# Moving one of the four weight differences of each Strassen set from the Vector engine to GpSimd, with its own semaphore

A Trainium2 kernel in raw Bass, reviewed for correctness before it was run.

## The reference

~~~python
import math
import jax, jax.numpy as jnp
from jax import lax
import numpy as np
D_MODEL = 4096
BATCH = 1
SEQ = 256
DEPTH = 1
MIX_WIDTH = D_MODEL
BRANCH_WIDTH = MIX_WIDTH // 4
HEAD_DIM = 128
N_FOX_HEADS = BRANCH_WIDTH // HEAD_DIM
N_SB_HEADS = BRANCH_WIDTH // HEAD_DIM
SSM_GROUP = 16
N_SSM_GROUPS = BRANCH_WIDTH // SSM_GROUP
SSM_STATE = 64
LRU_BLOCKS = 16
LRU_BLOCK = BRANCH_WIDTH // LRU_BLOCKS
CONV_WIDTH = 4
LRU_C = 8.0
Q_BLOCK = 128
RMS_EPS = 1e-6
N_IN = 12 * BRANCH_WIDTH + N_FOX_HEADS
kernel_name = "hybrid_fox_sb_s5_rglru_parallel"
def rmsnorm(x, g):
    xf = x.astype(jnp.float32)
    y = xf * lax.rsqrt(jnp.mean(xf * xf, axis=-1, keepdims=True) + RMS_EPS)
    return (y * g.astype(jnp.float32)).astype(x.dtype)
def _split_heads(t, n_heads):
    b, l, _ = t.shape
    return t.reshape(b, l, n_heads, HEAD_DIM).transpose(0, 2, 1, 3)
def _merge_heads(t):
    b, h, l, d = t.shape
    return t.transpose(0, 2, 1, 3).reshape(b, l, h * d)
def _to_blocks(t):
    b, h, l = t.shape[:3]
    t = t.reshape((b, h, l // Q_BLOCK, Q_BLOCK) + t.shape[3:])
    return jnp.moveaxis(t, 2, 0)
def forgetting_attention(q, k, v, log_f):
    b, h, l, d = q.shape
    nb = l // Q_BLOCK
    cum_f = jnp.cumsum(log_f, axis=-1)
    k_pos = jnp.arange(l)
    scale = d ** -0.5
    def one_block(args):
        q_blk, f_blk, bi = args
        q_pos = bi * Q_BLOCK + jnp.arange(Q_BLOCK)
        s = jnp.einsum('bhqd,bhkd->bhqk', q_blk, k).astype(jnp.float32) * scale
        s = s + f_blk[..., :, None] - cum_f[..., None, :]
        mask = k_pos[None, :] <= q_pos[:, None]
        p = jax.nn.softmax(jnp.where(mask, s, -jnp.inf), axis=-1)
        return jnp.einsum('bhqk,bhkd->bhqd', p.astype(v.dtype), v)
    out = lax.map(one_block, (_to_blocks(q), _to_blocks(cum_f), jnp.arange(nb)))
    return jnp.moveaxis(out, 0, 2).reshape(b, h, l, d)
def stick_breaking_attention(q, k, v):
    b, h, l, d = q.shape
    nb = l // Q_BLOCK
    k_pos = jnp.arange(l)
    scale = d ** -0.5
    def one_block(args):
        q_blk, bi = args
        q_pos = bi * Q_BLOCK + jnp.arange(Q_BLOCK)
        z = jnp.einsum('bhqd,bhkd->bhqk', q_blk, k).astype(jnp.float32) * scale
        mask = k_pos[None, :] < q_pos[:, None]
        log_keep = jnp.where(mask, jax.nn.log_sigmoid(-z), 0.0)
        after = lax.cumsum(log_keep, axis=3, reverse=True) - log_keep
        w = jnp.where(mask, jnp.exp(jax.nn.log_sigmoid(z) + after), 0.0)
        return jnp.einsum('bhqk,bhkd->bhqd', w.astype(v.dtype), v)
    out = lax.map(one_block, (_to_blocks(q), jnp.arange(nb)))
    return jnp.moveaxis(out, 0, 2).reshape(b, h, l, d)
def _linear_scan(a, bx):
    def combine(left, right):
        a_l, b_l = left
        a_r, b_r = right
        return a_r * a_l, a_r * b_l + b_r
    _, hs = lax.associative_scan(combine, (a, bx), axis=1)
    return hs
def s5_mixer(u, a_re, a_im, log_dt, b_re, b_im, c_re, c_im, d_skip, w_glu, b_glu):
    bsz, l, w = u.shape
    uf = u.astype(jnp.float32).reshape(bsz, l, N_SSM_GROUPS, SSM_GROUP)
    dt = jnp.exp(log_dt.astype(jnp.float32))[:, None]
    lam = lax.complex(a_re.astype(jnp.float32), a_im.astype(jnp.float32))
    lam_bar = jnp.exp(lam * dt)
    b_c = lax.complex(b_re.astype(jnp.float32), b_im.astype(jnp.float32))
    b_bar = ((lam_bar - 1.0) / lam)[..., None] * b_c
    bu = jnp.einsum('gph,blgh->blgp', b_bar, uf.astype(jnp.complex64))
    states = _linear_scan(jnp.broadcast_to(lam_bar, bu.shape), bu)
    c_c = lax.complex(c_re.astype(jnp.float32), c_im.astype(jnp.float32))
    y = jnp.einsum('ghp,blgp->blgh', c_c, states).real
    y = y + d_skip.astype(jnp.float32).reshape(N_SSM_GROUPS, SSM_GROUP) * uf
    y = jax.nn.gelu(y.reshape(bsz, l, w))
    y = y * jax.nn.sigmoid(y @ w_glu.astype(jnp.float32) + b_glu.astype(jnp.float32))
    return y.astype(u.dtype)
def rglru_mixer(xb, conv_w, conv_b, w_r, b_r, w_i, b_i, lam):
    bsz, l, w = xb.shape
    xc = lax.conv_general_dilated(
        xb, conv_w[:, None, :], window_strides=(1,), padding=[(CONV_WIDTH - 1, 0)],
        dimension_numbers=('NWC', 'WIO', 'NWC'), feature_group_count=w) + conv_b
    xf = xc.astype(jnp.float32)
    xblk = xf.reshape(bsz, l, LRU_BLOCKS, LRU_BLOCK)
    r = jax.nn.sigmoid(jnp.einsum('blni,nio->blno', xblk, w_r.astype(jnp.float32)).reshape(bsz, l, w)
                       + b_r.astype(jnp.float32))
    i = jax.nn.sigmoid(jnp.einsum('blni,nio->blno', xblk, w_i.astype(jnp.float32)).reshape(bsz, l, w)
                       + b_i.astype(jnp.float32))
    log_a = LRU_C * r * jax.nn.log_sigmoid(lam.astype(jnp.float32))
    a = jnp.exp(log_a)
    bx = jnp.sqrt(-jnp.expm1(2.0 * log_a)) * (i * xf)
    return _linear_scan(a, bx).astype(xb.dtype)
def hybrid_layer(h, g_pre, w_in, b_forget, ssm_a_re, ssm_a_im, ssm_log_dt, ssm_b_re, ssm_b_im,
                 ssm_c_re, ssm_c_im, ssm_d, w_glu, b_glu, conv_w, conv_b, w_rgate, b_rgate,
                 w_igate, b_igate, lru_lambda, w_out, g_post):
    bw = BRANCH_WIDTH
    u = rmsnorm(h, g_pre)
    p = u @ w_in
    sizes = [bw] * 4 + [N_FOX_HEADS] + [bw] * 4 + [bw] * 2 + [bw] * 2
    (fq, fk, fv, fgate, f_logit, sq, sk, sv, sgate,
     su, ssm_gate, lx, lru_gate) = jnp.split(p, np.cumsum(sizes)[:-1].tolist(), axis=-1)
    log_f = jax.nn.log_sigmoid(f_logit.astype(jnp.float32) + b_forget.astype(jnp.float32))
    o_fox = forgetting_attention(_split_heads(fq, N_FOX_HEADS), _split_heads(fk, N_FOX_HEADS),
                                 _split_heads(fv, N_FOX_HEADS), log_f.transpose(0, 2, 1))
    o_fox = _merge_heads(o_fox) * jax.nn.silu(fgate)
    o_sb = stick_breaking_attention(_split_heads(sq, N_SB_HEADS), _split_heads(sk, N_SB_HEADS),
                                    _split_heads(sv, N_SB_HEADS))
    o_sb = _merge_heads(o_sb) * jax.nn.silu(sgate)
    o_ssm = s5_mixer(su, ssm_a_re, ssm_a_im, ssm_log_dt, ssm_b_re, ssm_b_im, ssm_c_re, ssm_c_im,
                     ssm_d, w_glu, b_glu) * jax.nn.silu(ssm_gate)
    o_lru = rglru_mixer(lx, conv_w, conv_b, w_rgate, b_rgate, w_igate, b_igate,
                        lru_lambda) * jax.nn.silu(lru_gate)
    mixed = jnp.concatenate([o_fox, o_sb, o_ssm, o_lru], axis=-1) @ w_out
    return h + rmsnorm(mixed, g_post)
def setup_inputs(seed: int = 0) -> dict:
    key = jax.random.key(seed)
    ks = jax.random.split(key, 24)
    f32 = jnp.float32
    bw, g, pst, hg = BRANCH_WIDTH, N_SSM_GROUPS, SSM_STATE, SSM_GROUP
    nrm = lambda k, shape, s: jax.random.normal(k, shape, f32) * s
    x = jax.random.normal(ks[0], (BATCH, SEQ, D_MODEL), f32)
    g_pre = 1.0 + nrm(ks[1], (DEPTH, D_MODEL), 0.02)
    w_in = nrm(ks[2], (DEPTH, D_MODEL, N_IN), D_MODEL ** -0.5)
    b_forget = jax.random.uniform(ks[3], (DEPTH, N_FOX_HEADS), f32, 1.0, 6.0)
    ssm_a_re = -0.5 + nrm(ks[4], (DEPTH, g, pst), 0.01)
    ssm_a_im = math.pi * jnp.arange(pst, dtype=f32) + nrm(ks[5], (DEPTH, g, pst), 0.01)
    ssm_log_dt = jax.random.uniform(ks[6], (DEPTH, g), f32, math.log(1e-3), math.log(1e-1))
    ssm_b_re = nrm(ks[7], (DEPTH, g, pst, hg), (2 * hg) ** -0.5)
    ssm_b_im = nrm(ks[8], (DEPTH, g, pst, hg), (2 * hg) ** -0.5)
    ssm_c_re = nrm(ks[9], (DEPTH, g, hg, pst), (2 * pst) ** -0.5)
    ssm_c_im = nrm(ks[10], (DEPTH, g, hg, pst), (2 * pst) ** -0.5)
    ssm_d = nrm(ks[11], (DEPTH, bw), 1.0)
    w_glu = nrm(ks[12], (DEPTH, bw, bw), bw ** -0.5)
    b_glu = nrm(ks[13], (DEPTH, bw), 0.02)
    conv_w = nrm(ks[14], (DEPTH, CONV_WIDTH, bw), CONV_WIDTH ** -0.5)
    conv_b = nrm(ks[15], (DEPTH, bw), 0.02)
    w_rgate = nrm(ks[16], (DEPTH, LRU_BLOCKS, LRU_BLOCK, LRU_BLOCK), LRU_BLOCK ** -0.5)
    b_rgate = nrm(ks[17], (DEPTH, bw), 0.1)
    w_igate = nrm(ks[18], (DEPTH, LRU_BLOCKS, LRU_BLOCK, LRU_BLOCK), LRU_BLOCK ** -0.5)
    b_igate = nrm(ks[19], (DEPTH, bw), 0.1)
    a_c = jax.random.uniform(ks[20], (DEPTH, bw), f32, 0.9, 0.999)
    s = a_c ** (1.0 / LRU_C)
    lru_lambda = jnp.log(s) - jnp.log1p(-s)
    w_out = nrm(ks[21], (DEPTH, MIX_WIDTH, D_MODEL), MIX_WIDTH ** -0.5)
    g_post = 1.0 + nrm(ks[22], (DEPTH, D_MODEL), 0.02)
    return {"x": x, "g_pre": g_pre, "w_in": w_in, "b_forget": b_forget,
            "ssm_a_re": ssm_a_re, "ssm_a_im": ssm_a_im, "ssm_log_dt": ssm_log_dt,
            "ssm_b_re": ssm_b_re, "ssm_b_im": ssm_b_im, "ssm_c_re": ssm_c_re, "ssm_c_im": ssm_c_im,
            "ssm_d": ssm_d, "w_glu": w_glu, "b_glu": b_glu, "conv_w": conv_w, "conv_b": conv_b,
            "w_rgate": w_rgate, "b_rgate": b_rgate, "w_igate": w_igate, "b_igate": b_igate,
            "lru_lambda": lru_lambda, "w_out": w_out, "g_post": g_post}
def reference(x, g_pre, w_in, b_forget, ssm_a_re, ssm_a_im, ssm_log_dt, ssm_b_re, ssm_b_im,
              ssm_c_re, ssm_c_im, ssm_d, w_glu, b_glu, conv_w, conv_b, w_rgate, b_rgate,
              w_igate, b_igate, lru_lambda, w_out, g_post):
    h = x
    for layer in range(DEPTH):
        h = hybrid_layer(h, g_pre[layer], w_in[layer], b_forget[layer], ssm_a_re[layer],
                         ssm_a_im[layer], ssm_log_dt[layer], ssm_b_re[layer], ssm_b_im[layer],
                         ssm_c_re[layer], ssm_c_im[layer], ssm_d[layer], w_glu[layer], b_glu[layer],
                         conv_w[layer], conv_b[layer], w_rgate[layer], b_rgate[layer],
                         w_igate[layer], b_igate[layer], lru_lambda[layer], w_out[layer],
                         g_post[layer])
    return h
_drawn_inputs = setup_inputs
def setup_inputs(seed=0):
    import zlib
    import numpy as np
    out = dict(_drawn_inputs(seed))
    spreads = {}
    factors = {'ssm_a_re': 64.0,
     'ssm_a_im': 31.504,
     'ssm_log_dt': 32.024,
     'ssm_b_re': 44.536,
     'ssm_b_im': 44.48,
     'ssm_c_re': 44.76,
     'ssm_c_im': 45.24,
     'b_glu': 8.0,
     'b_rgate': 6.531,
     'b_igate': 3.875,
     'g_post': 11.743}
    for name, (base, spread) in spreads.items():
        noise = np.random.default_rng([zlib.crc32(name.encode()), seed]).standard_normal(out[name].shape)
        drawn = base * np.exp(spread * noise) if base else spread * noise
        out[name] = __import__('jax').numpy.asarray(drawn.astype(out[name].dtype))
    for name, factor in factors.items():
        out[name] = (out[name] * factor).astype(out[name].dtype)
    return out
~~~

## The kernel before

This version passed the check below.

Parts that the change does not touch are left out, as marked.

~~~python
import math
from contextlib import ExitStack
import concourse.bass as bass
from concourse import mybir
F32 = mybir.dt.float32
F32R = mybir.dt.float32r
BF16 = mybir.dt.bfloat16
ACT = mybir.ActivationFunctionType
ALU = mybir.AluOpType
AX = mybir.AxisListType
P = 128
D = 4096
T = 256
TT = T // P
NK = D // P
BW = D // 4
FT = BW // P
BLK = 512
JB = BLK // P
KC = 2
CH = NK // KC
CW = KC * BLK
RING = 4
LEAD = RING - 1
STATE, HG = 64, 16
SJ = 4
N_IN_BLOCKS = 24
N_OUT_BLOCKS = D // BLK
N_BLOCKS = N_IN_BLOCKS + N_OUT_BLOCKS
B_SRC, B_QK, B_V, B_G1, B_G2, B_OUT = 0, 4, 12, 16, 20, 24
GLU_B = B_V + 1
GLU_CH = FT
EPS = 1e-6
QK_SCALE = float(P) ** -0.25
LRU_C = 8.0
ROUND = 1.5 * 2.0 ** 23
TWO_PI = 6.283185
# ... lines 38 to 40 left out
NEG = -1.0e30
SSM0, LRU0, FOX0, SB0, KEY0 = 0, FT, 2 * FT, 3 * FT, 4 * FT
PC = {}
# ... lines 44 to 48 left out
NPAR = _at
TAP0, CONV_B, B_R, B_I, LOG_A, B_GLU = 0, 4, 5, 6, 7, 8
N_PAIRS = 3
SETS = NK // (2 * KC)
S_SETS = (0, 2, 4, 6)
COMB_SETS = (0, 2, 4, 6)
PAIR_RING = RING + 1
S_OPS, N_OPS = 7, 4
B11, B22, T1, B21, T3, T2, T4 = range(S_OPS)
SET0 = [sum(S_OPS if n in S_SETS else N_OPS for n in range(t)) for t in range(SETS + 1)]
PAIR_OPS = SET0[SETS]
N_PAIR_OPS = N_PAIRS * PAIR_OPS
OPS0 = B_OUT * CH + GLU_CH + CH
RAW0 = (B_OUT * CH + GLU_CH + CH) // RING
OUT_LAST = N_OUT_BLOCKS - 1
# ... lines 64 to 71 left out
def hybrid_trunk(nc, x, par, bt, ct, wfg, wglu, wri, gpost, wall, out):
    ctx = ExitStack()
    with ctx:
        def sb(name, shape, dt=F32):
            return ctx.enter_context(nc.sbuf_tensor(name, shape, dt))
        def sem(name):
            return ctx.enter_context(nc.semaphore(name))
# ... lines 79 to 82 left out
        with nc.sbuf_tensor("br_r", [P, 6 * FT, T], F32R) as br_r:
            pass
        br = sb("br", [P, 6 * FT, T])
        with nc.sbuf_tensor("y_vals", [P, TT, 2 * BW], F32R) as y_vals:
            pass
        vals = sb("vals", [P, TT, 2 * BW])
        with nc.sbuf_tensor("w_hi_last", [P, CW], F32R) as cross_r:
            pass
        cross = sb("cross", [P, JB, T])
        with nc.sbuf_tensor("scr_r", [P, D + CW], F32R) as scr_r:
# ... lines 93 to 99 left out
        neg_rows = nc.dram_tensor("neg_f_rows", (FT, T), F32, kind="Internal").ap()
# ... lines 101 to 104 left out
        main = ctx.enter_context(nc.psum_tensor("main", [P, 4, BLK], F32))
        side = ctx.enter_context(nc.psum_tensor("side", [P, 4, BLK], F32))
# ... lines 107 to 112 left out
        PE_COLS = len(pe_banks) * BLK
# ... lines 114 to 127 left out
        def out_slot(c):
            return ((N_PAIR_OPS + RING) % PAIR_RING + c) % RING
        def raw_at(t, j):
            return w_raw[:, j, :] if t % 2 == 0 else raw_two[j]
        def comb(t, j):
# ... lines 133 to 190 left out
        HW, QW = D // 2, D // 4
# ... lines 192 to 205 left out
        consts, const_steps = sem("consts"), sem("const_steps")
        pa, pd = sem("pa"), sem("pd")
        wf_zero, wf_ready, u_ready = sem("wf_zero"), sem("wf_ready"), sem("u_ready")
        fl_mm, fl_act, fl_dve = sem("fl_mm"), sem("fl_act"), sem("fl_dve")
        bt_in, ct_in, p5_ready, su_ready = sem("bt_in"), sem("ct_in"), sem("p5_ready"), sem("su_ready")
        s5_ang, s5_frac, s5_trig, s5_cosd = sem("s5_ang"), sem("s5_frac"), sem("s5_trig"), sem("s5_cosd")
        s5_cq, s5_cprime = sem("s5_cq"), sem("s5_cprime")
        s5_bmm, s5_cmm, s5_dve, s5_done, side_free = (sem(n) for n in
                                                      ("s5_bmm", "s5_cmm", "s5_dve", "s5_done", "side_free"))
        gelu_done, wr_in = sem("gelu_done"), sem("wr_in")
        y_hi, y_lo = sem("y_hi"), sem("y_lo")
        lru_v, lru_mm, lru_act, lru_done = sem("lru_v"), sem("lru_mm"), sem("lru_act"), sem("lru_done")
        glu_act, glu_free, glu_sig, glu_applied = (sem(n) for n in ("glu_act", "glu_free", "glu_sig", "glu_applied"))
        lf_ready, qs_ready, vs_ready = sem("lf_ready"), sem("qs_ready"), sem("vs_ready")
        dec_mm, neg_f_out, neg_f_in, bias_copy, bias_ready, at_biased = (sem(n) for n in (
            "dec_mm", "neg_f_out", "neg_f_in", "bias_copy", "bias_ready", "at_biased"))
        at_scores, at_max, at_exp, at_inv, at_norm = (sem(n) for n in
                                                      ("at_scores", "at_max", "at_exp", "at_inv", "at_norm"))
        at_tr, at_ptd, at_out, at_o = sem("at_tr"), sem("at_ptd"), sem("at_out"), sem("at_o")
        sb_act, sb_dve = sem("sb_act"), sem("sb_dve")
        mix_hi, mix_lo = sem("mix_hi"), sem("mix_lo")
        comb_sum, comb_hi, comb_lo = sem("comb_sum"), sem("comb_hi"), sem("comb_lo")
        weighed = sem("weighed")
        raw_x = [sem(f"raw_x{n}") for n in range(RING)]
        t_sum, p1_out, s_sum, c_sum = sem("t_sum"), sem("p1_out"), sem("s_sum"), sem("c_sum")
        g_in, xl_in = sem("g_in"), [sem("xl_in0"), sem("xl_in1")]
        o_sq, o_ss = sem("o_sq"), sem("o_ss")
        fin_act, fin_dve, fin_sum, stored = (sem(n) for n in ("fin_act", "fin_dve", "fin_sum", "stored"))
        fin_base, fin_diag, fin_pe, fin_row = (sem(n) for n in ("fin_base", "fin_diag", "fin_pe", "fin_row"))
        N_CONST = 8
        T_AT, S5_T_AT = 1, 4
        LAST = RING + 1
        FOX_AT, SB_AT = (T_AT, 6, 11), (T_AT, 7, 13)
        LRU_AT = (1, 8)
        MIX_AT, MIX_LATE = (4, 5, 6, 7, 10, 11, 12, 13, 15), 3
        PAR_BLOCK = 2
        COMB_AT, COMB_LATE = {4: 0, 7: 1, 10: 2}, SET0[3]
        FL_AT, FL_BLOCK = (2, 3, 4, 5, 6, 8, 10, 11), 2
        SPLIT = [2, 3, 4, 5] + [c + LEAD for c in range(4, CH + 1)]
        Y_AT = (9, 11, 13)
        TURN_AT, TRIG_AT = (CH - 2, 0, 3, 6), (0, 1, 4, 7)
        V_READ = B_G1 * TT
        IN_FREE = N_IN_BLOCKS * TT
        T_GATE = B_V
        block = ctx.enter_context(nc.Block())
        @block.sync
        def _(sp):
            def load_x(n):
                for a in range(TT):
                    sp.dma_start(x_rows[:, a, n * BLK:(n + 1) * BLK],
                                 x[a * P:(a + 1) * P, n * BLK:(n + 1) * BLK]).then_inc(x_in[n], 16)
            def load(b, c):
                sp.dma_start(w_raw[:, c % RING, :],
                             wall[bass.ds(b, 1), :, c * CW:(c + 1) * CW].rearrange("b p n -> (b p) n")
                             ).then_inc(raw_in[c % RING], 16)
            load_x(0)
            sp.dma_start(w_raw[:, 0, 0:BLK], wall[0, :, 0:BLK]).then_inc(raw_half, 16)
            sp.dma_start(w_raw[:, 0, BLK:CW], wall[0, :, BLK:CW]).then_inc(raw_in[0], 16)
            load(0, 1)
            load_x(1)
# ... lines 266 to 269 left out
            for c in range(CH):
                sp.wait_ge(lo_ready, c + 1)
                load((c + RING) // CH, (c + RING) % CH)
                if 4 <= c + 3 < D // BLK:
                    load_x(c + 3)
            def load_glu(f):
                sp.dma_start(w_raw[:, f % RING, :], wglu[f:f + 1, :, :].rearrange("f p n -> (f p) n")
                             ).then_inc(raw_in[f % RING], 16)
            with sp.Fori(1, GLU_B - 1) as b:
                for c in range(CH):
                    sp.wait_ge(lo_ready, b * CH + c + 1)
                    load(b + (c + RING) // CH, (c + RING) % CH)
            for c in range(CH + GLU_CH):
                sp.wait_ge(lo_ready, (GLU_B - 1) * CH + c + 1)
                n = c + RING
                if n < CH:
                    load(GLU_B - 1, n)
                elif n < CH + GLU_CH:
                    load_glu(n - CH)
                else:
                    load(GLU_B, n - CH - GLU_CH)
            with sp.Fori(GLU_B, B_OUT) as b:
                for c in range(CH):
                    sp.wait_ge(lo_ready, b * CH + (GLU_CH + c + 1))
                    load(b + (c + RING) // CH, (c + RING) % CH)
            for c in range(CH - RING):
                sp.wait_ge(lo_ready, B_OUT * CH + (GLU_CH + c + 1))
                load(B_OUT, c + RING)
            def load_set(p, t):
                for j in (0, 1, 2, 3) if p == 0 and t == 0 else (2, 3, 0, 1) if t == SETS - 1 else (0, 2, 3, 1):
                    if t >= 2:
                        sp.wait_ge(lo_ready, OPS0 + p * PAIR_OPS + raw_last_op(t - 2, j) + 1)
                    elif p > 0:
                        sp.wait_ge(lo_ready, OPS0 + (p - 1) * PAIR_OPS + raw_last_op(t + SETS - 2, j) + 1)
                    elif t == 0:
                        sp.wait_ge(lo_ready, OPS0 - RING + j + 1)
                    else:
                        sp.wait_ge(at_o, 2 * FT)
                        sp.wait_ge(t_free, T_GATE + B_OUT - B_G1)
                        sp.wait_ge(comb_lo, 4 * len(COMB_AT))
                    b, c = B_OUT + 1 + 2 * p + j // KC, 2 * t + j % 2
                    sp.dma_start(raw_at(t, j), wall[b, :, c * CW:(c + 1) * CW]
                                 ).then_inc(raw_in[j] if t % 2 == 0 else raw_x[j], 16)
            for p in range(N_PAIRS):
                for t in range(SETS):
                    load_set(p, t)
            for c in range(CH):
                if c < RING:
                    sp.wait_ge(lo_ready, OPS0 + (N_PAIRS - 1) * PAIR_OPS + raw_last_op(SETS - 2, c) + 1)
                else:
                    sp.wait_ge(lo_ready, OPS0 + N_PAIR_OPS + c - RING + 1)
                load(N_BLOCKS - 1, c)
            for n, (a, lo, hi) in enumerate(pieces):
                sp.wait_ge(fin_sum, n + 1)
                sp.dma_start(out[a * P:(a + 1) * P, lo:hi], mixed[:, a, lo:hi]).then_inc(stored, 16)
            sp.wait_ge(stored, 16 * (len(pieces) + len(pe_banks)))
        @block.tensor
        def _(pe):
            def chunk_tm(b, c, bank0, free, mixed_parts=False, past=0, slot0=0):
                pe.wait_ge(lo_ready, b * CH + (past + c + 1))
                if mixed_parts:
                    pe.wait_ge(mix_lo, KC * (c + 1))
                s = (slot0 + c) % RING
                for a in range(TT):
                    if c == 0:
                        free(a)
                    for kk in range(KC):
                        k = KC * c + kk
                        u_h, u_l = acts[:, k, a * P:(a + 1) * P], acts[:, k, T + a * P:T + (a + 1) * P]
                        wh, wl = w_hi[:, s, kk * BLK:(kk + 1) * BLK], w_lo[:, s, kk * BLK:(kk + 1) * BLK]
                        pe.matmul(main[:, bank0 + a, :], u_h, wh, start=(k == 0), stop=False)
                        pe.matmul(main[:, bank0 + a, :], u_h, wl, start=False, stop=False)
                        mm = pe.matmul(main[:, bank0 + a, :], u_l, wh, start=False, stop=(k == NK - 1))
                    if c == CH - 1 and a < TT - 1:
                        mm.then_inc(tm_done, 1)
                mm.then_inc(w_used, 1)
            def first_chunk():
                for k in range(KC):
# ... lines 348 to 350 left out
                    else:
                        pe.wait_ge(lo_ready, 1)
                    wh, wl = w_hi[:, 0, k * BLK:(k + 1) * BLK], w_lo[:, 0, k * BLK:(k + 1) * BLK]
                    for a in range(TT):
# ... lines 355 to 486 left out
            def glu_chunk(f):
                pe.wait_ge(lo_ready, GLU_B * CH + f + 1)
                if f >= 2:
                    pe.wait_ge(glu_free, f - 1)
# ... lines 491 to 498 left out
            pe.wait_ge(t_free, T_GATE)
            pe.wait_ge(y_lo, len(y_groups))
            for f in range(GLU_CH):
                glu_chunk(f)
# ... lines 503 to 566 left out
            def pair_product(m, parts, bank, first, last):
                pe.wait_ge(lo_ready, OPS0 + m + 1)
                hi, lo = split_slot(m)
                for kk in range(KC):
# ... lines 571 to 581 left out
            def strassen_set(p, t):
                m, k0 = p * PAIR_OPS + SET0[t], 2 * KC * t
                first, last = t == S_SETS[0], t == S_SETS[-1]
                if first:
                    if p > 0:
                        pe.wait_ge(p1_out, p)
                pair_product(m + B11, mixed_parts(k0, 0), P1_BANK, first, last).then_inc(w_used, 1)
                if p == 0:
                    pe.wait_ge(comb_lo, 4 * COMB_SETS.index(t) + 4)
                if first and p > 0:
                    pe.wait_ge(c_sum, 4 * p - 3)
                pair_product(m + B22, comb_parts(t, 3), P3_BANK, first, False).then_inc(w_used, 1)
                if first:
                    if p == 0:
                        pe.wait_ge(at_o, 2 * FT)
                    else:
                        pe.wait_ge(s_sum, 4 * p)
                pair_product(m + T1, comb_parts(t, 0), P5_BANK, first, last).then_inc(w_used, 1)
                if first:
                    if p == 0:
                        pe.wait_ge(bank_free, IN_FREE + TT)
                    else:
                        pe.wait_ge(c_sum, 4 * p - 1)
                pair_product(m + B21, mixed_parts(k0 + KC, 0), P2_BANK, first, False).then_inc(w_used, 1)
                pair_product(m + T3, comb_parts(t, 2), P7_BANK, first, last).then_inc(w_used, 1)
                pair_product(m + T2, comb_parts(t, 1), P6_BANK, first, last).then_inc(w_used, 1)
                if first and p > 0:
                    pe.wait_ge(c_sum, 4 * p)
                pair_product(m + T4, mixed_parts(k0 + KC, 1), P4_BANK, first, False).then_inc(w_used, 1)
            def plain_set(p, t):
                m, k0 = p * PAIR_OPS + SET0[t], 2 * KC * t
                last = t == SETS - 1
                for i in range(RING):
# ... lines 615 to 618 left out
                    pair_product(m + i, mixed_parts(k, 0), top, False, done)
                    pair_product(m + i, mixed_parts(k, 1), low, t == 1 and j == 2, done).then_inc(w_used, 1)
            def last_block(n, u):
                def freed(a):
                    if a == 0:
                        pe.wait_ge(p1_out, N_PAIRS)
                    else:
                        pe.wait_ge(c_sum, 4 * N_PAIRS - 3)
                for c in range(CH - LAST):
                    chunk_tm(0, c, 2 * u, freed, past=OPS0 + N_PAIR_OPS, slot0=out_slot(0))
                for a in range(TT):
                    for c in range(CH - LAST, CH):
                        pe.wait_ge(lo_ready, OPS0 + N_PAIR_OPS + c + 1)
                        for kk in range(KC):
                            k, s = KC * c + kk, out_slot(c)
# ... lines 634 to 641 left out
            def last_rows():
                cols = lambda ap, n: ap[:, n * BLK:(n + 1) * BLK]
                pe.wait_ge(xl_in[1], 16 * FT)
                pe.wait_ge(s_sum, 4 * N_PAIRS)
                pe.wait_ge(c_sum, 4 * N_PAIRS)
                for n, bank in enumerate(pe_banks):
                    pe.matmul(bank, ident[:, :], cols(x_late[1], n), start=True, stop=False)
                pe.wait_ge(fin_diag, 1)
                for n, bank in enumerate(pe_banks):
                    pe.matmul(bank, diag, cols(mixed[:, 1, :], n), start=False, stop=True).then_inc(fin_pe, 1)
            first_out_block()
            pe.wait_ge(t_free, T_GATE + B_OUT - B_G1)
            for p in range(N_PAIRS):
                for t in range(SETS):
                    if t in S_SETS:
                        strassen_set(p, t)
                    else:
                        plain_set(p, t)
            last_block(N_OUT_BLOCKS - 1, 1)
            last_rows()
        @block.scalar
        def _(act):
            def high(b, c):
                act.wait_ge(raw_in[c % RING], b * (16 * CH // RING) + 16 * (c // RING + 1))
                if not (isinstance(b, int) and b * CH + c < RING):
                    act.wait_ge(w_used, b * CH + (c - RING + 1))
                act.activation(w_hi[:, c % RING, :], w_raw[:, c % RING, :], ACT.Copy).then_inc(hi_ready, 1)
            def high_pair(m):
                p, t, i = op_place(m)
                j = {B11: 0, B22: 3, T1: 0, B21: 1, T3: 2, T2: 3, T4: 1}[i] if t in S_SETS else plain_slot(t, i)
                if m == 0:
                    act.wait_ge(at_o, 2 * FT)
                if t in S_SETS and i in (T1, T2, T3, T4):
                    sums = 4 * (p * len(S_SETS) + S_SETS.index(t))
                    act.wait_ge(t_sum, sums + {T1: 1, T3: 2, T2: 3, T4: 4}[i])
                elif t % 2 == 0:
                    act.wait_ge(raw_in[j], 16 * (RAW0 + p * SETS // 2 + t // 2 + 1))
                else:
                    act.wait_ge(raw_x[j], 16 * (p * SETS // 2 + t // 2 + 1))
                act.wait_ge(w_used, OPS0 + m - PAIR_RING + 1)
                act.activation(split_slot(m)[0], raw_at(t, j), ACT.Copy).then_inc(hi_ready, 1)
            def high_out(c):
                act.wait_ge(raw_in[c % RING], 16 * (RAW0 + N_PAIRS * SETS // 2 + c // RING + 1))
                if c < CH - 1:
                    act.wait_ge(w_used, OPS0 + N_PAIR_OPS + c - (PAIR_RING if c < RING - 1 else RING) + 1)
                    act.activation(w_hi[:, out_slot(c), :], w_raw[:, c % RING, :],
                                   ACT.Copy).then_inc(hi_ready, 1)
                else:
                    act.activation(w_hi_last, w_raw[:, c % RING, :], ACT.Copy).then_inc(hi_ready, 1)
            def take_rows(b, place, func, scale, past=0):
                for a in range(TT):
                    if a < TT - 1:
                        act.wait_ge(tm_done, b * (TT - 1) + a + 1)
                    else:
                        act.wait_ge(w_used, b * CH + (past + CH))
                    act.activation(place(a), main[:, a, :], func, scale=scale[:, a:a + 1]).then_inc(bank_free, 1)
            def take_turned(n):
                act.wait_ge(t_done, n + 1)
                act.activation(br[:, bass.ds(n * JB, JB), :], turned, ACT.Copy).then_inc(t_free, 1)
# ... lines 701 to 717 left out
            for k in range(4):
                take_high(k)
                if k == 1:
                    act.wait_ge(raw_half, 16)
                    act.activation(w_hi[:, 0, 0:BLK], w_raw[:, 0, 0:BLK], ACT.Copy).then_inc(hi_half, 1)
                    act.wait_ge(raw_in[0], 16)
                    act.activation(w_hi[:, 0, BLK:CW], w_raw[:, 0, BLK:CW], ACT.Copy).then_inc(hi_ready, 1)
                if k == 3:
# ... lines 726 to 921 left out
            def sb_block(i):
                for c in range(CH):
                    high(i + B_G2, GLU_CH + c + LEAD)
                    if isinstance(i, int) and c in MIX_AT:
                        act.wait_ge(w_used, (B_OUT - 1) * CH + GLU_CH + MIX_AT.index(c) + 1)
                        mix_high(MIX_AT.index(c))
                    for a in range(2):
# ... lines 929 to 1033 left out
        def _(dve):
# ... lines 1035 to 1235 left out
            def s5_block(i):
                for c in range(CH):
# ... lines 1238 to 1240 left out
                    if c // 3 < SJ:
# ... lines 1242 to 1245 left out
                        if part == 0:
# ... lines 1247 to 1251 left out
                            dve.tensor_tensor(wide(s5_m2), wide(bu)[:, ::-1, :], wide(sin),
                                              ALU.mult).then_inc(s5_dve, 1)
                            dve.wait_ge(s5_dve, done + 2)
                            dve.tensor_tensor(s5_m1, s5_m1, s5_m2, ALU.add).then_inc(s5_dve, 1)
                        if part == 1:
                            radius = s5_now[:, SJ + j:SJ + j + 1].to_broadcast([P, T])
                            dve.wait_ge(p5_ready, i + 1)
                            dve.wait_ge(s5_dve, done + 3)
                            for r in range(2):
                                dve.tensor_tensor_scan(s5_g[:, r * T:(r + 1) * T], radius,
                                                       s5_m1[:, r * T:(r + 1) * T], 0.0,
                                                       ALU.mult, ALU.add).then_inc(s5_dve, 1)
                        if part == 2:
                            dve.wait_ge(s5_dve, done + 5)
                            dve.tensor_tensor(wide(s5_m1), wide(s5_g), both(cos), ALU.mult).then_inc(s5_dve, 1)
                            dve.tensor_tensor(wide(s5_m2), wide(s5_g)[:, ::-1, :], wide(sin),
                                              ALU.mult).then_inc(s5_dve, 1)
                            dve.wait_ge(s5_dve, done + 7)
                            dve.tensor_tensor(hs, s5_m1, s5_m2, ALU.subtract).then_inc(s5_done, 1)
                    if c == 3 * SJ - 1 and not (isinstance(i, int) and i > 0):
                        dve.wait_ge(s5_cprime, i + 1)
# ... lines 1273 to 1280 left out
            def v_block(i):
                past = 0 if isinstance(i, int) and i == 0 else GLU_CH
                for c in range(CH):
# ... lines 1284 to 1286 left out
                    if c in Y_AT and isinstance(i, int) and i == 0:
# ... lines 1288 to 1290 left out
                        dve.tensor_tensor(group[:, :, T:2 * T], br[:, SSM0 + k:SSM0 + k + group.shape[1], :],
                                          group[:, :, 0:T].bitcast(F32), ALU.subtract).then_inc(y_lo, 1)
                    if c == 0 and isinstance(i, int) and i == 1:
                        add_glu(FT - 1)
# ... lines 1295 to 1298 left out
                    for a, at in enumerate(LRU_AT):
                        f, done = i * 2 + a, i * 18 + 9 * a
                        now = lambda n: lru_now[:, n:n + 1]
                        if c == at:
                            dve.wait_ge(lo_ready, (i + B_V) * CH + (past + at + LEAD + 1))
                            dve.tensor_scalar(lru_now, lru_par[:, f, :], 1.0, None, ALU.mult).then_inc(lru_v, 1)
                            dve.tensor_scalar(lru_x, br[:, LRU0 + f, :], 1.0, None, ALU.mult).then_inc(lru_v, 1)
                            dve.wait_ge(lru_v, done + 2)
                            dve.tensor_scalar(lru_xc, lru_x, now(TAP0 + 3), now(CONV_B), ALU.mult,
                                              ALU.add).then_inc(lru_v, 1)
                            for s in range(1, 4):
                                dve.wait_ge(lru_v, done + 2 + s)
                                dve.scalar_tensor_tensor(lru_xc[:, s:T], lru_x[:, 0:T - s], now(TAP0 + 3 - s),
                                                         lru_xc[:, s:T], ALU.mult, ALU.add).then_inc(lru_v, 1)
# ... lines 1313 to 1316 left out
                        if c == at + 6:
                            dve.wait_ge(lru_act, i * 12 + 6 * a + 6)
                            dve.tensor_tensor(lru_x, lru_ri[:, T:2 * T], lru_xc, ALU.mult).then_inc(lru_v, 1)
                            dve.wait_ge(lru_v, done + 8)
                            dve.tensor_tensor(lru_x, lru_x, lru_s, ALU.mult).then_inc(lru_v, 1)
                            dve.wait_ge(lru_v, done + 9)
                            dve.tensor_tensor_scan(br[:, LRU0 + f, :], lru_a, lru_x, 0.0, ALU.mult,
                                                   ALU.add).then_inc(lru_done, 1)
# ... lines 1325 to 1376 left out
            def mix_low(c):
                for k in range(KC * c, KC * (c + 1)):
                    dve.wait_ge(mix_hi, k + 1)
                    dve.tensor_tensor(acts[:, k, T:2 * T], br[:, k, :], acts[:, k, 0:T].bitcast(F32),
                                      ALU.subtract).then_inc(mix_lo, 1)
            def make_combs(n):
                t = COMB_SETS[n]
# ... lines 1384 to 1389 left out
                if n:
                    dve.wait_ge(comb_lo, done)
                dve.tensor_tensor(into(0), part(k1, 1), part(k2, 1), ALU.add).then_inc(comb_sum, 1)
                dve.tensor_tensor(into(2), part(k1, 0), part(k1, 1), ALU.subtract).then_inc(comb_sum, 1)
                dve.wait_ge(comb_sum, done + 1)
                dve.tensor_tensor(into(1), into(0), part(k1, 0), ALU.subtract).then_inc(comb_sum, 1)
                dve.wait_ge(comb_sum, done + 3)
                dve.tensor_tensor(into(3), part(k2, 0), into(1), ALU.subtract).then_inc(comb_sum, 1)
            def comb_low(n):
                t = COMB_SETS[n]
                dve.wait_ge(comb_sum, 4 * n + 4)
                for q, j in enumerate((0, 2, 1, 3)):
                    dve.wait_ge(comb_hi, 4 * n + q + 1)
                    dve.tensor_tensor(comb(t, j)[:, :, P:2 * P], comb_sums[n // 3][:, j, :, :],
                                      comb(t, j)[:, :, 0:P].bitcast(F32), ALU.subtract).then_inc(comb_lo, 1)
            def sb_block(i):
                for c in range(CH):
# ... lines 1407 to 1411 left out
                    for a in range(2):
# ... lines 1413 to 1417 left out
                        if c == SB_AT[a] + 2:
                            dve.wait_ge(sb_act, i * 6 + 3 * a + 3)
                            dve.scalar_tensor_tensor(at_sp, side[:, 0, 0:3 * P], 0.0, at_e, ALU.max,
                                                     ALU.add).then_inc(sb_dve, 1)
                            dve.wait_ge(sb_dve, done + 1)
                            dve.tensor_tensor_scan(at_r[:, 0:P][:, ::-1], ones[:, 0:P],
                                                   at_sp[:, 0:P][:, ::-1], 0.0, ALU.mult,
                                                   ALU.add).then_inc(sb_dve, 1)
                            dve.tensor_tensor_scan(at_r[:, P:3 * P][:, ::-1], ones,
                                                   at_sp[:, P:3 * P][:, ::-1], 0.0, ALU.mult,
                                                   ALU.add).then_inc(sb_dve, 1)
                            dve.wait_ge(sb_dve, done + 3)
                            dve.tensor_tensor(at_e, side[:, 0, 0:3 * P], at_r, ALU.subtract).then_inc(sb_dve, 1)
                    if c == T_AT + 3:
                        head_out(i * 2 + (FT - 1))
                    if c == SB_AT[2] + 1:
                        head_out(i * 2 + FT)
            with dve.Fori(0, B_OUT - B_G2 - 1) as i:
                sb_block(i)
            sb_block(B_OUT - B_G2 - 1)
            def first_rows():
                for a in range(TT):
                    dve.wait_ge(o_sq, a + 1)
                    dve.tensor_scalar(mixed[:, a, 0:BLK], main[:, a, :], 1.0, None, ALU.mult).then_inc(bank_free, 1)
                dve.tensor_copy(ss_all, ss_new).then_inc(o_ss, 1)
            def low_pair(m):
                p, t, i = op_place(m)
                j = {B11: 0, B22: 3, T1: 0, B21: 1, T3: 2, T2: 3, T4: 1}[i] if t in S_SETS else plain_slot(t, i)
                hi, lo = split_slot(m)
                dve.wait_ge(hi_ready, OPS0 + m + 1)
                dve.wait_ge(w_used, OPS0 + m - PAIR_RING + 1)
                dve.tensor_tensor(lo, raw_at(t, j), hi.bitcast(F32), ALU.subtract).then_inc(lo_ready, 1)
                if t not in S_SETS:
                    return
                b11, b21, b12, b22 = (raw_at(t, n) for n in range(RING))
                sums = 4 * (p * len(S_SETS) + S_SETS.index(t))
                if i == B11:
                    dve.wait_ge(raw_in[2], 16 * (RAW0 + p * SETS // 2 + t // 2 + 1))
                    dve.wait_ge(lo_ready, OPS0 + m + 1)
                    dve.tensor_tensor(b11, b12, b11, ALU.subtract).then_inc(t_sum, 1)
                if i == B22:
                    dve.wait_ge(t_sum, sums + 1)
                    dve.tensor_tensor(b12, b22, b12, ALU.subtract).then_inc(t_sum, 1)
                    dve.wait_ge(t_sum, sums + 2)
                    dve.wait_ge(lo_ready, OPS0 + m + 1)
                    dve.tensor_tensor(b22, b22, b11, ALU.subtract).then_inc(t_sum, 1)
                if i == B21:
                    dve.wait_ge(t_sum, sums + 3)
                    dve.wait_ge(lo_ready, OPS0 + m + 1)
                    dve.tensor_tensor(b21, b21, b22, ALU.subtract).then_inc(t_sum, 1)
            def low_out(c):
                dve.wait_ge(hi_ready, OPS0 + N_PAIR_OPS + c + 1)
                if c < CH - 1:
                    dve.wait_ge(w_used, OPS0 + N_PAIR_OPS + c - (PAIR_RING if c < RING - 1 else RING) + 1)
                    s = out_slot(c)
                    dve.tensor_tensor(w_lo[:, s, :], w_raw[:, c % RING, :], w_hi[:, s, :].bitcast(F32),
                                      ALU.subtract).then_inc(lo_ready, 1)
                else:
                    dve.tensor_tensor(w_lo_last, w_raw[:, c % RING, :], w_hi_last.bitcast(F32),
                                      ALU.subtract).then_inc(lo_ready, 1)
            def first_out_block():
                for c in range(CH):
                    if c + LEAD < CH:
                        low(B_OUT, GLU_CH + c + LEAD)
                    else:
                        low_pair(c + LEAD - CH)
                    if c == T_AT + 1:
                        head_out(2 * FT - 1)
                        dve.wait_ge(at_o, 2 * FT)
                        apply_gate(B_OUT - B_G1 - 1)
                    if MIX_LATE <= c < MIX_LATE + CH - len(MIX_AT):
                        mix_low(c - MIX_LATE + len(MIX_AT))
# ... lines 1490 to 1496 left out
            def shared_sums(p):
                c11, c12, c21, c22 = (mixed[:, a, pair_cols(p, n)] for a in range(TT) for n in range(2))
                dve.wait_ge(w_used, OPS0 + p * PAIR_OPS + SET0[S_SETS[-1]] + S_OPS)
                dve.wait_ge(p1_out, p + 1)
                dve.tensor_tensor(c21, P6_BANK, c11, ALU.add).then_inc(s_sum, 1)
                dve.wait_ge(s_sum, 4 * p + 1)
                dve.tensor_tensor(c12, P5_BANK, c21, ALU.add).then_inc(s_sum, 1)
                dve.wait_ge(s_sum, 4 * p + 2)
                dve.tensor_tensor(c21, P7_BANK, c21, ALU.add).then_inc(s_sum, 1)
                dve.wait_ge(s_sum, 4 * p + 3)
                dve.tensor_tensor(c22, P5_BANK, c21, ALU.add).then_inc(s_sum, 1)
            def own_sum(p, n, a):
                bank = ((P2_BANK, P4_BANK), (P3_BANK, X22_BANK))[n][a]
                dve.wait_ge(w_used, OPS0 + p * PAIR_OPS + SET0[SETS - 1] + 2 * (1 - n) + 2)
                dve.wait_ge(s_sum, 4 * p + 4)
                part = mixed[:, a, pair_cols(p, n)]
                dve.tensor_tensor(part, bank, part, ALU.add).then_inc(c_sum, 1)
            def add_squares(p):
                for q in range(2):
# ... lines 1516 to 1602 left out
        def _(pool):
# ... lines 1604 to 1628 left out
            with pool.Fori(0, B_V - B_QK) as i:
                def fraction(j):
                    g = i * SJ + j
                    pool.wait_ge(s5_ang, g * 3 + 3)
                    if j:
                        pool.wait_ge(s5_trig, g * 4)
                    pool.tensor_tensor(s5_f, s5_k, s5_a, ALU.subtract).then_inc(s5_frac, 1)
                def output_factors():
                    now = lambda n: s5_now[:, n * SJ:(n + 1) * SJ].unsqueeze(2).to_broadcast([P, SJ, 2 * HG])
# ... lines 1638 to 1662 left out
                                   ALU.add).then_inc(bias_copy, 1)
                pool.tensor_copy(bias[:, 1, :], neg[:, 0, :]).then_inc(bias_ready, 1)
            fetch_queries(0)
            make_bias(0, 0)
            fetch_values(0)
            pool.wait_ge(at_scores, 1)
            fetch_queries(1)
            make_bias(1, 1)
            pool.wait_ge(at_out, 1)
            fetch_values(1)
            with pool.Fori(1, FT // 2) as i:
                for a in range(2):
                    h = i * 2 + a
                    pool.wait_ge(at_scores, h)
                    fetch_queries(h)
                    pool.wait_ge(at_max, h - 1)
                    make_bias(h, a)
                    pool.wait_ge(at_out, h)
                    fetch_values(h)
            with pool.Fori(FT, 2 * FT) as h:
                pool.wait_ge(at_scores, h)
                fetch_queries(h)
                pool.wait_ge(at_out, h)
                fetch_values(h)
def _lay_out(v):
    import numpy as np
    f32 = np.float32
    sizes = [BW] * 4 + [FT] + [BW] * 8
    at = np.cumsum([0] + sizes)
    names = ["fq", "fk", "fv", "fg", "fl", "sq", "sk", "sv", "sg", "su", "ug", "lx", "lg"]
    where = {n: int(a) for n, a in zip(names, at)}
    w_in, w_out = v["w_in"][0], v["w_out"][0]
    wall = np.empty((N_BLOCKS, P, NK, BLK), f32)
    order = ["su", "lx", "fq", "sq", "fk", "sk", "fv", "sv", "ug", "lg", "fg", "sg"]
    for n, name in enumerate(order):
        for half in range(BW // BLK):
            a = where[name] + half * BLK
            wall[n * (BW // BLK) + half] = w_in[:, a:a + BLK].reshape(NK, P, BLK).transpose(1, 0, 2)
    rows = np.concatenate([w_out[2 * BW:4 * BW], w_out[0:2 * BW]], axis=0)
    for n in range(N_OUT_BLOCKS):
        wall[N_IN_BLOCKS + n] = rows[:, n * BLK:(n + 1) * BLK].reshape(NK, P, BLK).transpose(1, 0, 2)
    wfg = w_in[:, where["fl"]:where["fl"] + FT].reshape(NK, P, FT).transpose(1, 0, 2)
    by_state = lambda a: a.reshape(BW // HG // 2, 2, STATE).transpose(1, 2, 0).reshape(P, -1)
    by_feature = lambda a: a.reshape(-1, P).T
    par = np.zeros((P, NPAR), f32)
    def put(name, a):
        par[:, PC[name][0]:PC[name][1]] = a
    put("g_pre", by_feature(v["g_pre"][0]))
    put("a_re", by_state(v["ssm_a_re"][0]))
    put("a_im", by_state(v["ssm_a_im"][0]))
    put("log_dt", by_state(np.repeat(v["ssm_log_dt"][0][:, None], STATE, axis=1)))
    put("b_forget", np.broadcast_to(np.tile(v["b_forget"][0], TT), (P, TT * FT)))
# ... lines 1715 to 1743 left out
def kernel(**inputs):
# ... lines 1745 to 1749 left out
    args = [nc.dram_tensor(f"in_{n}", a.shape, mybir.dt.from_np(a.dtype), kind="ExternalInput").ap()
            for n, a in arrays.items()]
    out = nc.dram_tensor("out_0", (T, D), F32, kind="ExternalOutput").ap()
# ... lines 1753 to 1756 left out
~~~

## The change

Each Strassen set of the output projection needs four differences of raw weight blocks, all of them formed on the Vector engine until now. The change gives the difference for T3, `b12 = b22 - b12`, to GpSimd, which is idle after attention. GpSimd forms it in two column halves that count on a new semaphore `t3_sum`. The T2 difference moves one product later, to follow GpSimd's read of `b22`, `t_sum` now counts three steps per set, and the loads into raw slot 0 wait for the later read of `b11`.

~~~diff
--- before.py
+++ after.py
@@ -226,9 +226,9 @@
         mix_hi, mix_lo = sem("mix_hi"), sem("mix_lo")
         comb_sum, comb_hi, comb_lo = sem("comb_sum"), sem("comb_hi"), sem("comb_lo")
         weighed = sem("weighed")
         raw_x = [sem(f"raw_x{n}") for n in range(RING)]
-        t_sum, p1_out, s_sum, c_sum = sem("t_sum"), sem("p1_out"), sem("s_sum"), sem("c_sum")
+        t_sum, t3_sum, p1_out, s_sum, c_sum = (sem(n) for n in ("t_sum", "t3_sum", "p1_out", "s_sum", "c_sum"))
         g_in, xl_in = sem("g_in"), [sem("xl_in0"), sem("xl_in1")]
         o_sq, o_ss = sem("o_sq"), sem("o_ss")
         fin_act, fin_dve, fin_sum, stored = (sem(n) for n in ("fin_act", "fin_dve", "fin_sum", "stored"))
         fin_base, fin_diag, fin_pe, fin_row = (sem(n) for n in ("fin_base", "fin_diag", "fin_pe", "fin_row"))
@@ -306,8 +306,12 @@
                     else:
                         sp.wait_ge(at_o, 2 * FT)
                         sp.wait_ge(t_free, T_GATE + B_OUT - B_G1)
                         sp.wait_ge(comb_lo, 4 * len(COMB_AT))
+                    if j == 0 and (t - 2) in S_SETS:
+                        sp.wait_ge(t_sum, 3 * (p * len(S_SETS) + S_SETS.index(t - 2)) + 2)
+                    elif j == 0 and t == 0 and p > 0:
+                        sp.wait_ge(t_sum, 3 * p * len(S_SETS) - 1)
                     b, c = B_OUT + 1 + 2 * p + j // KC, 2 * t + j % 2
                     sp.dma_start(raw_at(t, j), wall[b, :, c * CW:(c + 1) * CW]
                                  ).then_inc(raw_in[j] if t % 2 == 0 else raw_x[j], 16)
             for p in range(N_PAIRS):
@@ -315,8 +319,10 @@
                     load_set(p, t)
             for c in range(CH):
                 if c < RING:
                     sp.wait_ge(lo_ready, OPS0 + (N_PAIRS - 1) * PAIR_OPS + raw_last_op(SETS - 2, c) + 1)
+                    if c == 0:
+                        sp.wait_ge(t_sum, 3 * N_PAIRS * len(S_SETS) - 1)
                 else:
                     sp.wait_ge(lo_ready, OPS0 + N_PAIR_OPS + c - RING + 1)
                 load(N_BLOCKS - 1, c)
             for n, (a, lo, hi) in enumerate(pieces):
@@ -671,10 +677,13 @@
                 j = {B11: 0, B22: 3, T1: 0, B21: 1, T3: 2, T2: 3, T4: 1}[i] if t in S_SETS else plain_slot(t, i)
                 if m == 0:
                     act.wait_ge(at_o, 2 * FT)
                 if t in S_SETS and i in (T1, T2, T3, T4):
-                    sums = 4 * (p * len(S_SETS) + S_SETS.index(t))
-                    act.wait_ge(t_sum, sums + {T1: 1, T3: 2, T2: 3, T4: 4}[i])
+                    done = p * len(S_SETS) + S_SETS.index(t)
+                    if i == T3:
+                        act.wait_ge(t3_sum, 2 * done + 2)
+                    else:
+                        act.wait_ge(t_sum, 3 * done + {T1: 1, T2: 2, T4: 3}[i])
                 elif t % 2 == 0:
                     act.wait_ge(raw_in[j], 16 * (RAW0 + p * SETS // 2 + t // 2 + 1))
                 else:
                     act.wait_ge(raw_x[j], 16 * (p * SETS // 2 + t // 2 + 1))
@@ -1449,21 +1458,19 @@
                 dve.tensor_tensor(lo, raw_at(t, j), hi.bitcast(F32), ALU.subtract).then_inc(lo_ready, 1)
                 if t not in S_SETS:
                     return
                 b11, b21, b12, b22 = (raw_at(t, n) for n in range(RING))
-                sums = 4 * (p * len(S_SETS) + S_SETS.index(t))
+                done = p * len(S_SETS) + S_SETS.index(t)
                 if i == B11:
                     dve.wait_ge(raw_in[2], 16 * (RAW0 + p * SETS // 2 + t // 2 + 1))
                     dve.wait_ge(lo_ready, OPS0 + m + 1)
                     dve.tensor_tensor(b11, b12, b11, ALU.subtract).then_inc(t_sum, 1)
-                if i == B22:
-                    dve.wait_ge(t_sum, sums + 1)
-                    dve.tensor_tensor(b12, b22, b12, ALU.subtract).then_inc(t_sum, 1)
-                    dve.wait_ge(t_sum, sums + 2)
-                    dve.wait_ge(lo_ready, OPS0 + m + 1)
+                if i == T1:
+                    dve.wait_ge(t3_sum, 2 * done + 2)
+                    dve.wait_ge(lo_ready, OPS0 + m)
                     dve.tensor_tensor(b22, b22, b11, ALU.subtract).then_inc(t_sum, 1)
                 if i == B21:
-                    dve.wait_ge(t_sum, sums + 3)
+                    dve.wait_ge(t_sum, 3 * done + 2)
                     dve.wait_ge(lo_ready, OPS0 + m + 1)
                     dve.tensor_tensor(b21, b21, b22, ALU.subtract).then_inc(t_sum, 1)
             def low_out(c):
                 dve.wait_ge(hi_ready, OPS0 + N_PAIR_OPS + c + 1)
@@ -1683,8 +1690,19 @@
                 pool.wait_ge(at_scores, h)
                 fetch_queries(h)
                 pool.wait_ge(at_out, h)
                 fetch_values(h)
+            def third_difference(p, t):
+                done = p * len(S_SETS) + S_SETS.index(t)
+                b12, b22 = raw_at(t, 2), raw_at(t, 3)
+                pool.wait_ge(raw_in[3], 16 * (RAW0 + p * SETS // 2 + t // 2 + 1))
+                pool.wait_ge(t_sum, 3 * done + 1)
+                for n in range(KC):
+                    cols = slice(n * BLK, (n + 1) * BLK)
+                    pool.tensor_tensor(b12[:, cols], b22[:, cols], b12[:, cols], ALU.subtract).then_inc(t3_sum, 1)
+            for p in range(N_PAIRS):
+                for t in S_SETS:
+                    third_difference(p, t)
 def _lay_out(v):
     import numpy as np
     f32 = np.float32
     sizes = [BW] * 4 + [FT] + [BW] * 8
~~~

## The check

The check is the build for the chip, then a run in the instruction-level simulator with its race detector on. The run must end, and the outputs must be finite and agree with the reference within bounds. The ways it can end:

A. it passes
B. a data race: two accesses to the same memory (SBUF, PSUM or DRAM) that nothing orders, a PSUM bank conflict among them
C. a semaphore race: a wait that different increments can meet, or an increment or clear that is not ordered with a wait and can change what the wait sees
D. deadlock or hang: instructions wait on each other for ever, whether the build finds the cycle, the simulator stops, or the run times out
E. NaN or inf turns up in an output or on the way
F. wrong values: finite, but they differ from the reference by more than the check allows
G. a read of memory that was never written or still holds another tile's data, or an access out of bounds
H. the build refuses the kernel: no space, an operand or instruction that the hardware rules do not allow, or a check of the builder such as low-precision accumulation
I. the chip stops the program with an error

## The review, before the run

Write `done = p*4 + index(t)` for the set number. `t_sum` now steps T1 = 3·done+1, T2 = 3·done+2, T4 = 3·done+3. `t3_sum` ends each set at 2·done+2.

**Raw slot 2 (`b12`).**
- The DMA fill reaches GpSimd through the Vector engine, which waits `raw_in[2]` before T1. GpSimd then waits `t_sum` at 3·done+1.
- T1 is the only reader of the raw `b12` besides GpSimd, so the in-place write is ordered after it.
- ScalarE's T3 split waits `t3_sum, 2 * done + 2`, so it sees both halves. The Vector low part follows through `hi_ready`.
- The slot's refill waits for T3's low part.

**Raw slot 3 (`b22`).**
- GpSimd waits `raw_in[3]` with the same count that ScalarE uses for B22.
- T2 overwrites the slot in `low_pair(T1)`. It must follow three readers: ScalarE's B22 split, by `hi_ready >= OPS0+m+1`; the B22 low part, by `lo_ready, OPS0 + m` (T1 is op 2 and B22 is op 1, so m counts it); and GpSimd, by `t3_sum`.
- All three are covered.

**Raw slot 0 (`b11`).** This place deserves the least trust.
- T2 used to read `b11` before T1's low part, so `lo_ready` of T1 protected the slot. T2 now reads it after that increment, so every later load into slot 0 needs a new wait.
- For t = 2, 4, 6 the wait is 3·(4p+index(t-2))+2, which is T2 of the set that last held the slot.
- For t = 0 and p > 0 the last holder is set 6 of pair p-1, with done = 4p-1 and T2 = 12p-1. The code has `3 * p * len(S_SETS) - 1`, the same number.
- For the last block the holder has done = 11 and T2 = 35. The code gives 3·3·4-1 = 35.
- Odd sets use `raw_two` and are plain, so they need nothing. The first load has no predecessor set.

**Raw slot 1 (`b21`).** T4 waits `t_sum` at 3·done+2 and B21's low part. Its read of `b22` stays ahead of T2's low part, which releases slot 3.

**Semaphore ambiguity.**
- The first half of the next set cannot count toward this set's `t3_sum`. It needs `t_sum` at 3·done+4, which comes after the Vector engine has waited for both halves of this set.
- ScalarE's T3 wait also precedes the next B11 split, and so the next T1.
- The next DMA on `raw_in[3]` follows T2's low part, and so follows GpSimd's wait.
- `t_sum` is incremented by one engine in order.

**Deadlock.**
- The Vector engine in `low_pair(T1)` needs GpSimd. GpSimd needs only `raw_in[3]` and T1, which was issued two low parts earlier.
- ScalarE's T3 and T2 splits are ops 4 and 5, and T2's needs work that the Vector engine reaches at op 2. Op 2 itself needs only ScalarE's op 2.
- Ops 0 to 2 of the first set run at the end of `first_out_block`. GpSimd's attention loops are over by then, since op 0's split waits `at_o, 2 * FT`.
- SP's new waits name work whose raw blocks were loaded earlier.
- `shared_sums` waits for op 39 of its pair, well past the last T1 (op 35), so the one-op delay closes no cycle there.

**GpSimd itself.**
- `tensor_tensor` with subtract on fp32 SBUF is already used in this block. The operands are SBUF, not PSUM.
- The Trainium skill's GPSIMD reference warns that consecutive Pool instructions are no barrier between the cores. The two halves touch disjoint columns and each core stays on its own partitions, so nothing depends on that order.
- KC·BLK = 1024 covers the full CW.

**Numerics.** The operands and fp32 subtractions are the same. One more semaphore is within the 256 on the core, of which some are reserved, by the visible list.

The remaining doubt is in parts not shown: the exact table of `raw_last_op`, and the places of the other ScalarE and Vector steps between products.

A 92%, B 3%, C 1%, D 2%, E 0.3%, F 0.7%, G 0.3%, H 0.5%, I 0.2%
Forecast: A

## The result

The version passed the check. It also gave the right result on a Trainium2 chip.

## An earlier try

An earlier version of this change failed with a data race:

~~~text
RaceCondition: Single-core race (core 0)
WRITE(w_raw) without proper synchronization with prior op READ(w_raw) which is DVE instruction #1061, but this WRITE is only synchronized with DVE instructions through #1060. The current op is SDMA packets on HWDGE queue of SP (qSPDynamicHW) engines 0,1,2,3,4,5,6,7,8,9,10,11,12,13,14,15 (#433 on engine 0).
Prior Instruction I-9770 : DVE TensorTensor wait:S[lo_ready]>=410 out=[dt.float32@w_raw_set+3072:[[4096, 128], [1, 1024]]] in=[dt.float32@w_raw_set+3072:[[4096, 128], [1, 1024]], dt.float32@w_raw_set:[[4096, 128], [1, 1024]]] op=AluOpType.subtract  update:S[t_sum]++1
Current Instruction I-484 :  SP DMACopy wait:S[lo_ready]>=411 out=[dt.float32@w_raw_set:[[4096, 128], [1, 1024]]] in=[dt.float32@in_wall_set+52432896:[[16384, 128], [1, 1024]]] queue=qSPDynamicHW mode=Copy oob_is_err=True cce_op=AluOpType.bypass single_packet=False ant_dge_precooked=True  update:S[raw_in0]+=16
~~~

From that version to this one:

~~~diff
--- before.py
+++ after.py
@@ -301,27 +301,33 @@
                         sp.wait_ge(lo_ready, OPS0 + p * PAIR_OPS + raw_last_op(t - 2, j) + 1)
                     elif p > 0:
                         sp.wait_ge(lo_ready, OPS0 + (p - 1) * PAIR_OPS + raw_last_op(t + SETS - 2, j) + 1)
                     elif t == 0:
                         sp.wait_ge(lo_ready, OPS0 - RING + j + 1)
                     else:
                         sp.wait_ge(at_o, 2 * FT)
                         sp.wait_ge(t_free, T_GATE + B_OUT - B_G1)
                         sp.wait_ge(comb_lo, 4 * len(COMB_AT))
+                    if j == 0 and (t - 2) in S_SETS:
+                        sp.wait_ge(t_sum, 3 * (p * len(S_SETS) + S_SETS.index(t - 2)) + 2)
+                    elif j == 0 and t == 0 and p > 0:
+                        sp.wait_ge(t_sum, 3 * p * len(S_SETS) - 1)
                     b, c = B_OUT + 1 + 2 * p + j // KC, 2 * t + j % 2
                     sp.dma_start(raw_at(t, j), wall[b, :, c * CW:(c + 1) * CW]
                                  ).then_inc(raw_in[j] if t % 2 == 0 else raw_x[j], 16)
             for p in range(N_PAIRS):
                 for t in range(SETS):
                     load_set(p, t)
             for c in range(CH):
                 if c < RING:
                     sp.wait_ge(lo_ready, OPS0 + (N_PAIRS - 1) * PAIR_OPS + raw_last_op(SETS - 2, c) + 1)
+                    if c == 0:
+                        sp.wait_ge(t_sum, 3 * N_PAIRS * len(S_SETS) - 1)
                 else:
                     sp.wait_ge(lo_ready, OPS0 + N_PAIR_OPS + c - RING + 1)
                 load(N_BLOCKS - 1, c)
             for n, (a, lo, hi) in enumerate(pieces):
                 sp.wait_ge(fin_sum, n + 1)
                 sp.dma_start(out[a * P:(a + 1) * P, lo:hi], mixed[:, a, lo:hi]).then_inc(stored, 16)
             sp.wait_ge(stored, 16 * (len(pieces) + len(pe_banks)))
         @block.tensor
         def _(pe):
~~~

## Which parts matter

Each of these was run through the same check:

- the change without its part at lines 675 to 676 (from `sums = 4 * (p * len(S_SETS) + S_SETS.index(t))`) of the kernel before: deadlocked ("DeadlockException: Deadlock detected! / simulate(): machine quiescent with 42 timeline(s) still parked — deadlock: /   core 0 I-10714: parked on SemWait { wait: SyncWait { sync_type: semaphore, id: 197, ant_name: Some("t_sum"), wait_mode: sem_ge_imm, wait_value: Some(4), wait_reg: None }, receive_overhead_ns: 35 }")

## Why

The change passes because each count that moved was renumbered on every engine that waits on it, and because the lengthened life of `b11` got a wait of its own. The earlier try and the run with a part left out bear on these two places.

**Slot 0 of `w_raw`.** Before the change, T2's difference `b22 - b11` was issued in `low_pair(B22)`, ahead of T1's low part. A refill that waited for T1's `lo_ready` therefore came after it. Now it is issued in `low_pair(T1)`, after that increment.

The earlier try kept only the old wait, and the race report fits this exactly. OPS0 is 24·16 + 8 + 16 = 408.
- The Vector read waits `lo_ready` at 410, which is `OPS0 + m` with m = 2, so it is set 0's T2 difference. Its second input is slot 0.
- The DMA waits 411, which is T1's low part and no more.
- The DMA's source offset, 52432896, is 25·2097152 + 4·1024: block 25, chunk 4. That is `load_set(0, 2)` with j = 0.

The repair is `sp.wait_ge(t_sum, 3 * (p * len(S_SETS) + S_SETS.index(t - 2)) + 2)`, here 2, the value T2's difference leaves. For the first set of a later pair the value is 12p-1, and for the last block 35. Both are the T2 step of the set 6 that last held the slot. No run above removes those two waits singly.

**ScalarE's counts.** `t_sum` now makes three steps a set, so T4 of set 0 ends at 3. In the run that kept the old lines, ScalarE's T4 split (op 6) waits for `sums + 4` = 4.

In code order that split comes first. The Vector engine then reaches `low_pair` of op 6, then the four ops of plain set 1, then `low_pair(B11)` of set t = 2, which gives the fourth step. `low_pair` of op 6 waits for the `hi_ready` that ScalarE's split would give. So ScalarE waits for a step that lies behind its own split, and the run deadlocked.

The parked wait on `t_sum` with value 4 fits this split. It also fits GpSimd's `pool.wait_ge(t_sum, 3 * done + 1)` for done = 1, which would be a victim. The message does not say which of the two it names.

**Slot 2.** GpSimd writes `b12` in place. T1's difference, the Vector engine's read of raw `b12`, precedes it through GpSimd's `pool.wait_ge(t_sum, 3 * done + 1)`. ScalarE reads the result behind `act.wait_ge(t3_sum, 2 * done + 2)`, after both halves. A wait for one half would let it read unfinished columns (not run).

**Slot 3.** T2's difference overwrites `b22`, which GpSimd also reads. `dve.wait_ge(t3_sum, 2 * done + 2)` holds the write back, and `dve.wait_ge(lo_ready, OPS0 + m)` covers the low part of B22. Dropping the first would leave GpSimd's read unordered with the overwrite (not run).

**Counts across sets.** GpSimd cannot start the next set's halves before `t_sum` reaches 3·done+4. The Vector engine gives that step only after waiting for both halves of the present set.

**Unsettled.** `raw_last_op` is not printed. The report pins it for slot 0 of set 0 only. No run above shows whether the change saves time.

## On a chip

This version also gave the right result on a Trainium2 chip, so correctness is confirmed there for that run. What stays open is speed: by the Trainium skill's SBUF page, a Vector instruction with two SBUF inputs and a GpSimd instruction that reads SBUF exclude each other, so each half of the moved difference may block such Vector work for its whole length, and no timing is shown.

## The review in hindsight

The forecast was right. The step that decided it was naming slot 0 as the place of least trust: "T2 used to read `b11` before T1's low part, so `lo_ready` of T1 protected the slot. T2 now reads it after that increment". The earlier try raced on exactly that pair of accesses. The review then worked out the three new wait values against the last holder of the slot, which closed it.

The renumbering was checked too, by listing T1, T2 and T4 as 3·done+1, 3·done+2 and 3·done+3. The review did not say what a stale factor of 4 on one engine would do. The run with ScalarE's old lines shows a deadlock.

Its doubt about `raw_last_op` was fair, as that table is left out. The printed `lo_ready` value of 411 settles it for slot 0 of set 0.

## What to carry to other kernels

When an instruction moves later on its engine, list every buffer it reads and ask which semaphore tells the refill that the buffer is free. A count that once came after the read may now come before it, and the refill then needs a wait on an increment that is given only after the read is done, here the moved instruction's own. When the number of increments per round changes, recompute every wait on that semaphore on every engine, since one stale factor can ask for a step that lies behind the waiter itself.
